# A change to a kernel

A Trainium2 kernel in raw Bass. Each change is traced through the code before it is run; then its result is given, and at the end why.

## The inputs

From the reference program:

~~~python
D_MODEL = 1024
BATCH = 1
SEQ = 512
DEPTH = 2
N_MIXERS = 4
D_FF = 2816
NORM_EPS = 1e-6
N_SUBLAYERS = 3
N_ADA = 3 * N_SUBLAYERS
POOL_WINDOWS = (2, 4, 8, 16)
POOL_GROUP = D_MODEL // len(POOL_WINDOWS)
POOL_MAX_W = max(POOL_WINDOWS)
FOX_HEADS = 16
FOX_HEAD_DIM = D_MODEL // FOX_HEADS
FOX_BLOCK = 128
S5_GROUP = 16
S5_GROUPS = D_MODEL // S5_GROUP
S5_STATE = 64
S5_DT_MIN = 1e-3
S5_DT_MAX = 1e-1
CONV_WIDTH = 3
LAYERS_PER_MIXER = tuple(len(range(m, DEPTH, N_MIXERS)) for m in range(N_MIXERS))
HEAD_DIM = 64
A_HEADS = 8
B_HEADS = 4
DILATED_CONFIGS = ((128, 1), (512, 4), (2048, 16))
MAX_WINDOW = 2048
Q_BLOCK = 128
A_WIDTH = A_HEADS * HEAD_DIM
B_QK_WIDTH = B_HEADS * 2 * HEAD_DIM
B_V_WIDTH = B_HEADS * 2 * HEAD_DIM
ATTN_IN = 3 * A_WIDTH + 2 * B_QK_WIDTH + B_V_WIDTH
ATTN_OUT = A_WIDTH + B_V_WIDTH
ATTN_SPLITS = (A_WIDTH, 2 * A_WIDTH, 3 * A_WIDTH, 3 * A_WIDTH + B_QK_WIDTH, 3 * A_WIDTH + 2 * B_QK_WIDTH)
LRU_WIDTH = D_MODEL
LRU_BLOCKS = 8
def setup_inputs(seed=0):
    out = dict(first_inputs(seed))
    for name, value in second_inputs(seed + 1).items():
        if name != "x":
            out[name + "_2"] = value
    return out
def setup_inputs(seed=0):
    import zlib
    import numpy as np
    out = dict(_drawn_inputs(seed))
    spreads = {}
    factors = {'norm_g': 3.893,
     'pool_scale': 3.228,
     'fox_q_gain': 8.0,
     'fox_k_gain': 8.0,
     'attn_norm_2': 3.626,
     'a_q_norm_2': 32.708,
     'a_k_norm_2': 40.372,
     'b_q_norm_2': 7.292,
     'b_k_norm_2': 7.352,
     'b_sub_norm_2': 157.857,
     'b_lam_q1_2': 32.448,
     'b_lam_k1_2': 200.0,
     'rec_norm_2': 20.439,
     'rec_conv_b_2': 13.783,
     'rec_gate_a_b_2': 58.646,
     'rec_gate_x_b_2': 57.278,
     'ffn_norm_2': 18.45,
     'ffn_conv_b_2': 31.924}
    for name, (base, spread) in spreads.items():
        noise = np.random.default_rng([zlib.crc32(name.encode()), seed]).standard_normal(out[name].shape)
        drawn = base * np.exp(spread * noise) if base else spread * noise
        out[name] = __import__('jax').numpy.asarray(drawn.astype(out[name].dtype))
    for name, factor in factors.items():
        out[name] = (out[name] * factor).astype(out[name].dtype)
    return out
~~~

## The kernel

This version passes the check below. Parts that the changes do not touch are left out, as marked.

~~~python
from contextlib import ExitStack
import numpy as np
import concourse.bass as bass
from concourse import mybir
F32, F32R, BF16, I32 = mybir.dt.float32, mybir.dt.float32r, mybir.dt.bfloat16, mybir.dt.int32
ALU = mybir.AluOpType
ACT = mybir.ActivationFunctionType
S, D, KT = 512, 1024, 8
DFF, FFN2 = 2816, 3072
NSUB = 6
ADA = 3 * D
EPS = 1e-6
RING = 4
HEADS, HD = 16, 64
MASKED = -1e30
RSQRT_SEED = float(0x5F3759DF)
SEG = [0, 128, 384, 768, 1280]
QORDER = (0, 2, 1, 3)
SUM_SLOT, LAST_SLOT = 3, 2
PIECE = 768
NPIECE = ADA // PIECE
LOG1P = [1 / 3, 1 / 5, 1 / 7, 1 / 9, 1 / 11, 1 / 13, 1 / 15]
_COLS = [("c", KT), ("adab", NSUB * 24), ("ng", NSUB * KT), ("pscale", KT), ("attn_norm", KT), ("rec_norm", KT),
# ... lines 24 to 26 left out
COL, NCOL = {}, 0
# ... lines 28 to 53 left out
        st = dict(f, kind=kind, **at)
        plan.append(st)
        add = dict(c=0, g=0, n=0, x=0, e=0, cv=0, q=0, a=0, o=0)
# ... lines 57 to 82 left out
    for st, after in zip(plan, plan[1:] + [None]):
        st["next"] = after if after is not None and after["kind"] == "norm" else None
    return plan, at["c"]
def chunks_to(nt, t):
    return ((t + 1) * nt + 7) // 8
def build(nc, A, out, upto=None):
    plan, NCH = make_plan(upto)
    ctx = ExitStack()
    with ctx:
        def sb(name, shape, dt=F32, at=None):
            return (at or ctx).enter_context(nc.sbuf_tensor(name, shape, dt))
        def sem(name):
            return ctx.enter_context(nc.semaphore(name))
# ... lines 96 to 98 left out
        X = sb("X", [128, KT, S])
        HH = sb("HH", [128, KT, S], F32R)
        HL = sb("HL", [128, KT, S], F32R)
        with ExitStack() as hidden:
            AH = sb("AH", [128, 12, S], F32R, hidden)
            AL = sb("AL", [128, 12, S], F32R, hidden)
# ... lines 105 to 107 left out
        with ExitStack() as temps:
            WK = sb("WK", [128, 4, S], F32, temps)
            SG = sb("SG", [128, 2, S], F32, temps)
            PR = sb("PR", [128, 2, S], F32, temps)
            HT = sb("HT", [128, 2, S], F32, temps)
            DIAG = sb("DIAG", [128, 4, 128], F32, temps)
            PADS = sb("PADS", [128, 2, S + 16], F32, temps)
        SP_ = sb("SP_", [128, 2, 1280])
        PTS = sb("PTS", [128, 10, 128])
        TB = sb("TB", [128, 2, 1280])
        sb("spare", [128, 288])
        par = sb("par", [128, NCOL])
        ident = sb("ident", [128, 128])
        identb = sb("identb", [128, 128], BF16)
        maskb = sb("maskb", [128, 128], BF16)
# ... lines 123 to 130 left out
        gains = sb("gains", [128, 8])
        NM = sb("NM", [128, 2, 4])
        Z = sb("Z", [128, 4, 4])
        rz = sb("rz", [128, 2, 4])
        QB = arena[:, 0:4096].rearrange("p (k t) -> p k t", k=KT)
        KB = arena[:, 4096:8192].rearrange("p (k t) -> p k t", k=KT)
        VB = arena[:, 8192:12288].rearrange("p (k c) -> p k c", k=4)
        XIN = QB.rearrange("p k t -> p (k t)").rearrange("p (a c) -> p a c", a=4)
        ADA0 = arena[:, 4096:12288].rearrange("p (a c) -> p a c", a=4)
        OT = acc[:, 0, 0:512].rearrange("p (q w) -> p q w", q=4)
        OTMP = acc[:, 0, 512:1024].rearrange("p (q w) -> p q w", q=4)
        GG = acc[:, :, :].rearrange("p a c -> p (a c)")[:, 0:4096].rearrange("p (k t) -> p k t", k=KT)
        RT = acc[:, :, :].rearrange("p a c -> p (a c)")[:, 4096:6144].rearrange("p (k t) -> p k t", k=4)
        def state(t):
            o = (4096 if t < 4 else 10240) + 512 * (t % 4)
            return arena[:, o:o + 512]
        PS = [ctx.enter_context(nc.psum_tensor(f"PS{i}", [128, 4, 512], F32)) for i in range(2)]
        def bank(b):
            return PS[b // 4][:, b % 4, :]
        negcum = nc.dram_tensor("negcum", (HEADS, S), F32, kind="Internal").ap()
        raw_full = [sem(f"raw_full{r}") for r in range(RING)]
        hi_done, lo_done, chunk_used, bank_free = sem("hi_done"), sem("lo_done"), sem("chunk_used"), sem("bank_free")
# ... lines 153 to 160 left out
                                                         sem("vec_step"), sem("act_step"))
        gate_act, act_hi, a_ready, conv_base, tap_done, prod = (sem("gate_act"), sem("act_hi"), sem("a_ready"),
                                                                sem("conv_base"), sem("tap_done"), sem("prod"))
        qk_square, qk_stat, qk_var, qk_root, qk_done = (sem("qk_square"), sem("qk_stat"), sem("qk_var"),
                                                        sem("qk_root"), sem("qk_done"))
        f_neg, f_exp, cum_done, cum_out = sem("f_neg"), sem("f_exp"), sem("cum_done"), sem("cum_out")
        bias_in = [sem("bias_in0"), sem("bias_in1")]
        score_done, s_ready, p_ready, tr_done, pt_act, pt_vec = (sem("score_done"), sem("s_ready"), sem("p_ready"),
                                                                 sem("tr_done"), sem("pt_act"), sem("pt_vec"))
        pv_done, o_norm, o_turned, o_hi, o_ready = (sem("pv_done"), sem("o_norm"), sem("o_turned"), sem("o_hi"),
                                                    sem("o_ready"))
# ... lines 172 to 179 left out
        def P(name, i=0, n=1):
            c = COL[name] + i
            return par[:, c:c + n]
        def attn_scales(fox):
            return [0, 0, 1, 1] if fox else [2, 3, 4, 5]
        def qk_dst(fox, i):
            if fox:
                return (QB if i < 2 else KB)[:, 4 * (i % 2):4 * (i % 2) + 4, :]
            return (QB if i % 2 == 0 else KB)[:, 4 * (i // 2):4 * (i // 2) + 4, :]
# ... lines 189 to 200 left out
            def load(c, slot):
                sp.dma_start(raw[:, slot, :], A["stream"][c, :, :]).then_inc(raw_full[slot], 16)
# ... lines 203 to 218 left out
        def _(pl):
# ... lines 220 to 225 left out
            def load_piece(m):
                if m >= 2:
                    pl.wait_ge(pool_step, 2 * (m - 1))
                s, k, c, n = pieces[m]
                layer, sub = s // 3, s % 3
                pl.dma_start(piece[:, m % 2, 0:n], A["ada_w"][layer, k * 128:(k + 1) * 128, sub * ADA + c:sub * ADA + c + n])\
                    .then_inc(piece_in[m % 2], 16)
# ... lines 233 to 250 left out
            for st in plan:
                if st["kind"] == "attend":
                    if st["fox"]:
                        pl.wait_ge(cum_done, 1)
                        pl.dma_start(negcum, HT[0:HEADS, 0, :]).then_inc(cum_out, 16)
                        pl.wait_ge(cum_out, 16)
                    for h in range(HEADS):
                        a = st["a"] + h
                        if h >= 2:
                            pl.wait_ge(s_ready, 4 * (a - 1))
                        elif h == 0:
                            pl.wait_ge(qk_done, 2 * (st["q"]))
                            pl.wait_ge(bank_free, st["g"])
                        if st["fox"]:
                            pl.dma_start(TB[:, a % 2, 0:S], negcum[h:h + 1, :].broadcast_to((128, S)))\
                                .then_inc(bias_in[a % 2], 16)
                        else:
                            hh = h if h < 8 else 8 + (h - 8) // 2
                            pl.dma_start(TB[:, a % 2, :], A["alibi"][hh, :, :]).then_inc(bias_in[a % 2], 16)
                if st["kind"] == "rec":
                    for b in range(KT):
                        pl.wait_ge(gates_done, b + 1)
                        pl.wait_ge(rc_ready, b + 1)
                        if b >= 1:
# ... lines 275 to 280 left out
        def _(act):
            at = dict(split=0)
            F = nc.scalar.activation
            def split(c, dc=0):
                r = c % RING
                act.wait_ge(raw_full[r], dc * 4 + 16 * (c // RING + 1))
                if c >= RING:
                    act.wait_ge(chunk_used, dc + (c + 1 - RING))
                F(wh[:, r, :], raw[:, r, :], ACT.Copy).then_inc(hi_done, 1)
            def split_until(n):
                while at["split"] < min(n, NCH):
                    split(at["split"])
                    at["split"] += 1
            def split_loop(n, dc):
                for c in range(at["split"], at["split"] + n):
                    split(c, dc)
# ... lines 297 to 304 left out
            def square(nm, k):
                n = nm["n"]
                if k % 4 < 3:
                    act.wait_ge(x_ready, nm["x"] - 6 + (k // 4) * 3 + k % 4 + 1)
                else:
                    act.wait_ge(bank_free, nm["g"] - 1 + k // 4)
                if 3 <= k <= 6:
                    act.wait_ge(sq_added, 6 * n + k - 2)
                slot = SUM_SLOT if k == 0 else LAST_SLOT if k == 7 else (k - 1) % 2
                F(WK[:, slot, :], X[:, k, :], ACT.Square).then_inc(sq_ready, 1)
            def tilewise_tail(st, c, nt):
                nm = st["next"]
                for t in range(4):
                    split_until(c + chunks_to(nt, t) + RING - 1)
                    if nm:
                        for k in (range(4) if t == 0 else ()):
                            square(nm, k)
                        square(nm, 4 + t)
                split_until(c + nt // 2 + RING)
            def hidden_group(st, e, g, c_end, cv, j, dt, it):
                act.wait_ge(chunk_used, c_end + it * 8)
                if st["conv"] is None:
                    F(SG[:, :, :], PS[g % 2][:, 0:2, :], ACT.Silu).then_inc(gate_act, 1)
                else:
                    for t in range(4):
                        col = COL["ffnconv"] + ((st["conv"] * 12 + j) * 4 + t) * 4
                        if isinstance(it, int):
                            w2, b = par[:, col + 2:col + 3], par[:, col + 3:col + 4]
                        else:
                            w2 = par[:, bass.ds(it * 32 + (col + 2), 1)]
                            b = par[:, bass.ds(it * 32 + (col + 3), 1)]
                        F(WK[:, t, :], PS[g % 2][:, t, :], ACT.Identity, bias=b, scale=w2).then_inc(conv_base, 1)
                    act.wait_ge(bank_free, g + 1 + it * 2)
                    F(SG[:, :, :], WK[:, 0:2, :], ACT.Gelu_apprx_tanh).then_inc(gate_act, 1)
                if st["conv"] is None:
                    act.wait_ge(bank_free, g + 1 + it * 2)
                else:
                    act.wait_ge(prod, cv + 1 + it * 2)
                dst = AH[:, dt:dt + 2, :] if isinstance(dt, int) else AH[:, bass.ds(dt, 2), :]
                F(dst, PR[:, :, :], ACT.Copy).then_inc(act_hi, 1)
            for st in plan:
# ... lines 346 to 396 left out
                elif kind == "attproj":
# ... lines 398 to 403 left out
                    for i in range(4):
# ... lines 405 to 414 left out
                        for p in range(2):
                            if p == 0:
                                act.wait_ge(qk_var, q + 1)
                            else:
                                act.wait_ge(bank_free, g + 1)
                            F(PR[:, :, :], SG[:, :, :], ACT.Abs_reciprocal_sqrt).then_inc(qk_root, 1)
                            split_until(c_end + RING + 2 + p)
                            if p == 0 or i == 3:
                                act.wait_ge(qk_done, 2 * q + p + 1)
                        c, g = c_end, g + 1
                    for i in range(2):
                        c += 4
                        split_until(c + RING)
                elif kind == "attend":
                    a0 = st["a"]
                    for i in range(HEADS + 3):
                        a = a0 + i
                        if i >= 3 and (i - 3) % 2 == 1:
                            pair = (i - 3) // 2
                            act.wait_ge(o_turned, a0 // 2 + pair + 1)
                            scale = 1.0 if (st["fox"] or pair < 4) else gains[:, 6:7]
                            F(HH[:, pair, :], bank(7), ACT.Copy, scale=scale).then_inc(o_hi, 1)
                        if i < HEADS:
                            for m, qt in enumerate(QORDER):
                                act.wait_ge(s_ready, 4 * a + m + 1)
                                if m == 0 and i >= 4:
                                    act.wait_ge(o_norm, a - 3)
                                seg = SP_[:, a % 2, SEG[qt]:SEG[qt + 1]]
                                F(seg, seg, ACT.Exp, bias=NM[:, a % 2, qt:qt + 1], scale=-1.0,
                                  accum_out=Z[:, a % 4, qt:qt + 1]).then_inc(p_ready, 1)
                        if 1 <= i <= HEADS:
                            act.wait_ge(tr_done, 3 * (a - 1) + 1)
                            if i >= 2 or a0 > 0:
                                act.wait_ge(pv_done, a - 1)
                            F(PTS[:, 0:4, :], bank(3), ACT.Copy).then_inc(pt_act, 1)
                elif kind == "rec":
                    c0, g0 = c, g
                    for i in range(2):
                        split_until(c + 4 + RING)
                        act.wait_ge(chunk_used, c + 4)
                        for t in range(4):
                            col = COL["recconv"] + (4 * i + t) * 5
# ... lines 457 to 499 left out
        def _(dve):
            at = dict(split=0, step=0)
            TT, TS, STT = nc.vector.tensor_tensor, nc.vector.tensor_scalar, nc.vector.scalar_tensor_tensor
            def link(ins):
                at["step"] += 1
                ins.then_inc(vec_step, 1)
                dve.wait_ge(vec_step, at["step"])
            def split(c, dc=0):
                r = c % RING
                dve.wait_ge(hi_done, dc + (c + 1))
                TT(wl[:, r, :], raw[:, r, :], wh[:, r, :].bitcast(F32), ALU.subtract).then_inc(lo_done, 1)
            def split_until(n):
                while at["split"] < min(n, NCH):
                    split(at["split"])
                    at["split"] += 1
            def rsqrt(y, v, t, last=None):
                link(TS(y.bitcast(I32), v.bitcast(I32), -0.5, RSQRT_SEED, ALU.mult, ALU.add))
                for i in range(3):
                    link(TT(t, v, y, ALU.mult))
                    link(STT(t, t, -0.5, y, ALU.mult, ALU.mult))
                    ins = STT(y, t, 1.5, y, ALU.add, ALU.mult)
                    if i == 2 and last is not None:
                        ins.then_inc(last, 1)
                    else:
                        link(ins)
            def log1p_half(w, e, z, p):
                link(TS(z, e, 2.0, None, ALU.add))
                link(nc.vector.reciprocal(z, z))
                link(TT(w, e, z, ALU.mult))
                link(TT(z, w, w, ALU.mult))
                link(TS(p, z, LOG1P[-1], None, ALU.mult))
                for cc in LOG1P[-2::-1]:
                    link(STT(p, p, cc, z, ALU.add, ALU.mult))
                link(STT(w, p, 1.0, w, ALU.add, ALU.mult))
# ... lines 534 to 554 left out
            def add_out(st, g, c_end, first, gate):
                dve.wait_ge(chunk_used, c_end)
                for t in range(4):
                    k = first + t
                    x, p = X[:, k, :], PS[g % 2][:, t, :]
                    if gate is None:
                        ins = TT(x, p, x, ALU.add)
                    else:
                        ins = STT(x, p, gate[:, k:k + 1], x, ALU.mult, ALU.add)
                    ins.then_inc(x_ready if t < 3 else bank_free, 1)
            def add_square(nm, k):
                dve.wait_ge(sq_ready, 8 * nm["n"] + k + 1)
                if k > 1:
                    dve.wait_ge(sq_added, 6 * nm["n"] + k - 1)
                TT(WK[:, SUM_SLOT, :], WK[:, SUM_SLOT, :], WK[:, (k - 1) % 2, :], ALU.add).then_inc(sq_added, 1)
# ... lines 570 to 602 left out
                        if t < 3:
                            add_square(nm, k)
                split_until(c + nt // 2 + RING)
            def hidden_group(st, e, g, cv, j, dt, it):
                dve.wait_ge(a_ready, e + 1 + it * 2)
                if st["conv"] is None:
                    dve.wait_ge(gate_act, e + 1 + it * 2)
                    TT(PR[:, :, :], SG[:, :, :], PS[g % 2][:, 2:4, :], ALU.mult).then_inc(bank_free, 1)
                else:
                    for tap in (1, 0):
                        sh = 2 - tap
                        for t in range(4):
                            col = COL["ffnconv"] + ((st["conv"] * 12 + j) * 4 + t) * 4 + tap
                            w = par[:, col:col + 1] if isinstance(it, int) else par[:, bass.ds(it * 32 + col, 1)]
                            dve.wait_ge(conv_base if tap else tap_done, 4 * cv + t + 1 + it * 8)
                            y = WK[:, t, sh:S]
                            ins = STT(y, PS[g % 2][:, t, 0:S - sh], w, y, ALU.mult, ALU.add)
                            if tap:
                                ins.then_inc(tap_done, 1)
                            elif t == 3:
                                ins.then_inc(bank_free, 1)
                    dve.wait_ge(gate_act, e + 1 + it * 2)
                    TT(PR[:, :, :], SG[:, :, :], WK[:, 2:4, :], ALU.mult).then_inc(prod, 1)
                dve.wait_ge(act_hi, e + 1 + it * 2)
                dst, hi = ((AL[:, dt:dt + 2, :], AH[:, dt:dt + 2, :]) if isinstance(dt, int) else
                           (AL[:, bass.ds(dt, 2), :], AH[:, bass.ds(dt, 2), :]))
                TT(dst, PR[:, :, :], hi.bitcast(F32), ALU.subtract).then_inc(a_ready, 1)
            for st in plan:
# ... lines 631 to 732 left out
                elif kind == "attproj":
# ... lines 734 to 749 left out
                    for i in range(4):
# ... lines 751 to 755 left out
                        for p in range(2):
# ... lines 757 to 764 left out
                            d = dst[:, 2 * p:2 * p + 2, :]
                            STT(d, d, gain, t, ALU.mult, ALU.mult).then_inc(qk_done, 1)
                            split_until(c + RING + 2 + p)
                        g += 1
                    for i in range(2):
                        c += 4
                        split_until(c + RING)
                        dve.wait_ge(chunk_used, c)
                        nc.vector.tensor_copy(VB[:, :, 512 * i:512 * i + 512], PS[g % 2][:, :, :]).then_inc(bank_free, 1)
                        g += 1
                elif kind == "attend":
                    a0, fox = st["a"], st["fox"]
                    for i in range(HEADS + 3):
                        a = a0 + i
                        if i < HEADS:
                            dve.wait_ge(bias_in[a % 2], 16 * (a // 2 + 1))
                            if i >= 2:
                                dve.wait_ge(tr_done, 3 * (a - 1))
                            for bk, qts in ((0, (0, 2)), (1, (1,)), (2, (3,))):
                                dve.wait_ge(score_done, 3 * a + bk + 1)
                                for qt in qts:
                                    w = 128 * (qt + 1)
                                    o = 128 if qt == 2 else 0
                                    bias = TB[:, a % 2, 0:w] if fox else TB[:, a % 2, SEG[qt]:SEG[qt + 1]]
                                    nc.vector.tensor_tensor_reduce(
                                        SP_[:, a % 2, SEG[qt]:SEG[qt + 1]], bank(bk)[:, o:o + w], bias, -1.0, 3e38,
                                        ALU.add, ALU.min, NM[:, a % 2, qt:qt + 1]).then_inc(s_ready, 1)
                        if 2 <= i <= HEADS + 1:
                            b = a - 2
                            h = i - 2
                            wide = not fox and h >= 8
                            W = 128 if wide else 64
                            o = OT[:, :, :] if wide else OT[:, :, 64 * (h % 2):64 * (h % 2) + 64]
                            pv = bank(6)[:, 0:4 * W].rearrange("p (q w) -> p q w", q=4)
                            dve.wait_ge(p_ready, 4 * b + 4)
                            if b >= 1:
                                dve.wait_ge(o_norm, b)
                            link(nc.vector.reciprocal(rz[:, 0, :], Z[:, b % 4, :]))
                            if wide and h % 2:
# ... lines 804 to 819 left out
                            else:
                                ins = TT(o, pv, rb, ALU.mult).then_inc(o_norm, 1)
                                if wide:
                                    dve.wait_ge(o_norm, b + 1)
                        if i >= 3 and (i - 3) % 2 == 1:
                            pair = (i - 3) // 2
                            dve.wait_ge(o_hi, a0 // 2 + pair + 1)
                            hh = HH[:, pair, :].bitcast(F32)
                            if fox or pair < 4:
                                ins = TT(HL[:, pair, :], bank(7), hh, ALU.subtract)
                            else:
                                ins = STT(HL[:, pair, :], bank(7), gains[:, 6:7], hh, ALU.mult, ALU.subtract)
                            ins.then_inc(o_ready if pair < KT - 1 else bank_free, 1)
                        if 1 <= i <= HEADS:
                            dve.wait_ge(tr_done, 3 * a)
                            if i >= 2 or a0 > 0:
                                dve.wait_ge(pv_done, a - 1)
                            nc.vector.tensor_copy(PTS[:, 4:8, :], bank(4))
                            nc.vector.tensor_copy(PTS[:, 8:10, :], bank(5)[:, 0:256]).then_inc(pt_vec, 1)
                elif kind == "rec":
                    c0 = c
                    for i in range(2):
# ... lines 842 to 862 left out
                    for t in range(KT):
                        if t % 2 == 0:
                            split_until(c0 + 8 + RING + t // 2)
                        T, R, RA = RT[:, 1, :], RT[:, 2, :], SG[:, 0, :]
# ... lines 867 to 894 left out
        def _(pe):
            MM = nc.tensor.matmul
# ... lines 897 to 913 left out
            def group(c, g, n, tiles, ready=None, inserts=None, dc=0, dg=0, swap=False):
                if g >= 2:
                    pe.wait_ge(bank_free, dg + (g - 1))
                for k in range(n):
                    if ready:
                        for s_, v in ready(k):
                            pe.wait_ge(s_, v)
                    unit(c + k // 2, k % 2, g, lambda j: tiles(k, j), k == 0, k == n - 1, dc, swap)
                    if inserts and k in inserts:
                        inserts[k]()
            def ada_sums(nm, i0, i1, g=None):
                s = nm["s"]
                if s == 0 and i0 == 0:
                    pe.wait_ge(ada0_step, KT)
                else:
                    pe.wait_ge(ada_ready, s + 1)
                for i in range(i0, i1):
                    mm = MM(PS[(nm["g"] if g is None else g) % 2][:, 1, i:i + 1], acc[:, s % 2, 128 * i:128 * i + 128], ones[:, 0:1],
                            start=True, stop=True)
                if i1 in (16, 24):
                    mm.then_inc(ada_sum, 1)
            def square_sums(nm, slot):
                if slot == SUM_SLOT:
                    pe.wait_ge(sq_added, 6 * nm["n"] + 6)
                else:
                    pe.wait_ge(sq_ready, 8 * nm["n"] + 8)
                for a in range(4):
                    mm = MM(PS[nm["g"] % 2][:, 0, a:a + 1], WK[:, slot, 128 * a:128 * a + 128], ones[:, 0:1],
                            start=(slot == SUM_SLOT and a == 0), stop=(slot == LAST_SLOT), skip_group_check=True)
                if slot == LAST_SLOT:
                    mm.then_inc(sq_used, 1)
            def tilewise(st, c, g, nt, operand):
                nm = st["next"]
                pe.wait_ge(bank_free, g - 1)
                for b in range(4 * nt):
# ... lines 949 to 961 left out
                    if b % 8 == 7:
                        mm.then_inc(chunk_used, 1)
                if nm and nt == 2:
                    square_sums(nm, SUM_SLOT)
            def h_tile(k, j):
                return HH[:, k, :], HL[:, k, :]
            def a_tile(k, j):
                return AH[:, k, :], AL[:, k, :]
            pe.wait_ge(par_in, 64)
            pe.wait_ge(const_done, 3)
            for st in plan:
# ... lines 973 to 1027 left out
                elif kind == "attproj":
                    q, pend = st["q"], []
                    def stat(gq, t, idx):
                        def go():
                            pe.wait_ge(qk_square, idx + 1)
                            MM(PS[gq % 2][:, t, :], bones[:, :], WK[:, t, :], start=True, stop=True).then_inc(qk_stat, 1)
                        return go
# ... lines 1035 to 1048 left out
                    for i in range(6):
                        ready = h_ready_at if i == 0 and not st["fox"] else None
                        if i < 4:
                            group(c, g, KT, h_tile, ready, inserts)
                            inserts = {2 + t: stat(g, t, 4 * (q + i) + t) for t in range(4)}
                        else:
                            group(c, g, KT, lambda k, j: (HH[:, k, 128 * j:128 * j + 128], HL[:, k, 128 * j:128 * j + 128]),
                                  None, inserts, swap=True)
                            inserts = None
                        c, g = c + 4, g + 1
                elif kind == "attend":
                    a0, fox = st["a"], st["fox"]
                    pe.wait_ge(bank_free, g)
                    pe.wait_ge(qk_done, 2 * st["q"])
                    blocks = [(qt, kt) for qt in QORDER for kt in range(qt + 1)]
                    for i in range(HEADS + 3):
                        a = a0 + i
                        if i < HEADS:
                            h = i
                            p0 = 64 * (h % 2)
                            qs, ks = QB[p0:p0 + 64, h // 2, :], KB[p0:p0 + 64, h // 2, :]
                            if i >= 1:
                                pe.wait_ge(s_ready, 4 * a)
                            for bk, qts in ((0, (0, 2)), (1, (1,)), (2, (3,))):
                                for qt in qts:
                                    w, o = 128 * (qt + 1), (128 if qt == 2 else 0)
                                    mm = MM(bank(bk)[:, o:o + w], qs[:, 128 * qt:128 * qt + 128], ks[:, 0:w],
                                            start=True, stop=not fox, skip_group_check=True)
                                    if fox:
                                        mm = MM(bank(bk)[:, o + w - 128:o + w], identb[:, :], maskb[:, :],
                                                start=False, stop=True, skip_group_check=True)
                                mm.then_inc(score_done, 1)
                        if i >= 3 and (i - 3) % 2 == 1:
                            pair = (i - 3) // 2
                            pe.wait_ge(o_norm, a0 + 2 * pair + 2)
                            if pair >= 1:
                                pe.wait_ge(o_ready, st["o"] + pair)
                            for qt in range(4):
                                mm = nc.tensor.transpose(bank(7)[:, 128 * qt:128 * qt + 128], OT[:, qt, :], ident[:, :])
                            mm.then_inc(o_turned, 1)
                        if 2 <= i <= HEADS + 1:
                            b, h = a - 2, i - 2
                            wide = not fox and h >= 8
                            W = 128 if wide else 64
                            col = 512 + 128 * ((h - 8) // 2) if wide else 64 * h
                            pe.wait_ge(pt_act, b + 1)
                            pe.wait_ge(pt_vec, b + 1)
                            if b >= 1:
                                pe.wait_ge(o_norm, b)
                            for m, (qt, kt) in enumerate(blocks):
                                mm = MM(bank(6)[:, W * qt:W * qt + W], PTS[:, m, :], VB[:, kt, col:col + W],
                                        start=(kt == 0), stop=(kt == qt), skip_group_check=True)
                            mm.then_inc(pv_done, 1)
                        if 1 <= i <= HEADS:
                            b = a - 1
                            if b >= 1:
                                pe.wait_ge(pt_act, b)
                                pe.wait_ge(pt_vec, b)
                            for m, (qt, kt) in enumerate(blocks):
                                if kt == 0:
                                    pe.wait_ge(p_ready, 4 * b + QORDER.index(qt) + 1)
                                mm = nc.tensor.transpose(bank(3 + m // 4)[:, 128 * (m % 4):128 * (m % 4) + 128],
                                                         SP_[:, b % 2, SEG[qt] + 128 * kt:SEG[qt] + 128 * kt + 128],
                                                         ident[:, :])
                                if m in (3, 7, 9):
                                    mm.then_inc(tr_done, 1)
                elif kind == "project":
                    if st["src"] == "attend":
                        ga = g - 1
                        def ready(k):
                            if k == KT - 1 or g % 2 == 1:
                                return [(bank_free, ga + 1)]
                            return [(o_ready, st["o"] - (KT - 1) + k + 1)]
                    else:
                        def ready(k):
                            return [(o_ready, st["o"] - KT + k + 1)]
# ... lines 1125 to 1148 left out
def _pack(inp):
    f = {k: np.asarray(v) for k, v in inp.items()}
    units = []
    def rows(w, k):
        return w[128 * k:128 * k + 128]
    def dense(w, cols):
        for c in cols:
            for k in range(w.shape[0] // 128):
                units.append(rows(w, k)[:, c:c + 512])
    def tilewise(w, c):
        nk = w.shape[0] // 128
        blocks = [rows(w, k)[:, c + 128 * j:c + 128 * j + 128] for j in range(4) for k in range(nk)]
        for i in range(0, len(blocks), 4):
            units.append(np.concatenate(blocks[i:i + 4], 1))
    def project(w):
        dense(w, (0,))
        tilewise(w, 512)
# ... lines 1166 to 1210 left out
    def put(name, a):
        a = np.asarray(a)
        par[:a.shape[0], COL[name]:COL[name] + a.shape[1]] = a
    def cols(v):
        return np.asarray(v).reshape(-1, 128).T
# ... lines 1216 to 1222 left out
    for n_, k_ in (("fq", "fox_q_gain"), ("fk", "fox_k_gain"), ("aq", "a_q_norm_2"), ("ak", "a_k_norm_2"),
                   ("bq", "b_q_norm_2"), ("bk", "b_k_norm_2")):
        put(n_, cols(np.tile(f[k_][0], 2)))
# ... lines 1226 to 1243 left out
    ident = np.eye(128, dtype=np.float32)
# ... lines 1245 to 1254 left out
        for qt in range(4):
            alibi[h, :, SEG[qt]:SEG[qt + 1]] = b[128 * qt:128 * qt + 128, 0:128 * (qt + 1)]
    return ident, mask, bones, alibi
def kernel(**inputs):
# ... lines 1259 to 1261 left out
    ident, mask, bones, alibi = _tables()
# ... lines 1263 to 1265 left out
    A = {n: nc.dram_tensor("in_" + n, a.shape, mybir.dt.from_np(a.dtype), kind="ExternalInput").ap() for n, a in arrays.items()}
    out = nc.dram_tensor("out", (1, S, D), F32, kind="ExternalOutput").ap()
# ... lines 1268 to 1271 left out
~~~

## The check

Each version is built for the chip and then run in the instruction-level simulator with its race detector on. The run must end, and the outputs must be finite and agree with the reference within bounds. A version can fail by a data race, a semaphore race, a deadlock, NaN or inf, wrong values, a read of memory that it has not written, or a refusal by the build. The simulator fills memory that was never written with NaN and refuses most reads of bytes that still belong to an earlier tile.

## Change 1, to the kernel above

~~~diff
--- before.py
+++ after.py
@@ -110,12 +110,11 @@
             SG = sb("SG", [128, 2, S], F32, temps)
             PR = sb("PR", [128, 2, S], F32, temps)
             HT = sb("HT", [128, 2, S], F32, temps)
-            DIAG = sb("DIAG", [128, 4, 128], F32, temps)
             PADS = sb("PADS", [128, 2, S + 16], F32, temps)
+            sb("spare", [128, 224], F32, temps)
         SP_ = sb("SP_", [128, 2, 1280])
         PTS = sb("PTS", [128, 10, 128])
         TB = sb("TB", [128, 2, 1280])
-        sb("spare", [128, 288])
         par = sb("par", [128, NCOL])
         ident = sb("ident", [128, 128])
         identb = sb("identb", [128, 128], BF16)
@@ -145,8 +144,8 @@
             o = (4096 if t < 4 else 10240) + 512 * (t % 4)
             return arena[:, o:o + 512]
         PS = [ctx.enter_context(nc.psum_tensor(f"PS{i}", [128, 4, 512], F32)) for i in range(2)]
-        def bank(b):
-            return PS[b // 4][:, b % 4, :]
+        def attend_bank(b, g):
+            return PS[(g + b // 4) % 2][:, b % 4, :]
         negcum = nc.dram_tensor("negcum", (HEADS, S), F32, kind="Internal").ap()
         raw_full = [sem(f"raw_full{r}") for r in range(RING)]
         hi_done, lo_done, chunk_used, bank_free = sem("hi_done"), sem("lo_done"), sem("chunk_used"), sem("bank_free")
@@ -161,8 +160,8 @@
                                                          sem("vec_step"), sem("act_step"))
         gate_act, act_hi, a_ready, conv_base, tap_done, prod = (sem("gate_act"), sem("act_hi"), sem("a_ready"),
                                                                 sem("conv_base"), sem("tap_done"), sem("prod"))
-        qk_square, qk_stat, qk_var, qk_root, qk_done = (sem("qk_square"), sem("qk_stat"), sem("qk_var"),
-                                                        sem("qk_root"), sem("qk_done"))
+        qk_square, qk_stat, qk_var, qk_root, qk_done, v_half = (sem("qk_square"), sem("qk_stat"), sem("qk_var"),
+                                                        sem("qk_root"), sem("qk_done"), sem("v_half"))
         f_neg, f_exp, cum_done, cum_out = sem("f_neg"), sem("f_exp"), sem("cum_done"), sem("cum_out")
         bias_in = [sem("bias_in0"), sem("bias_in1")]
         score_done, s_ready, p_ready, tr_done, pt_act, pt_vec = (sem("score_done"), sem("s_ready"), sem("p_ready"),
@@ -260,7 +259,6 @@
                             pl.wait_ge(s_ready, 4 * (a - 1))
                         elif h == 0:
                             pl.wait_ge(qk_done, 2 * (st["q"]))
-                            pl.wait_ge(bank_free, st["g"])
                         if st["fox"]:
                             pl.dma_start(TB[:, a % 2, 0:S], negcum[h:h + 1, :].broadcast_to((128, S)))\
                                 .then_inc(bias_in[a % 2], 16)
@@ -321,6 +319,14 @@
                             square(nm, k)
                         square(nm, 4 + t)
                 split_until(c + nt // 2 + RING)
+            def head_exp(a, i):
+                for m, qt in enumerate(QORDER):
+                    act.wait_ge(s_ready, 4 * a + m + 1)
+                    if m == 0 and i >= 4:
+                        act.wait_ge(o_norm, a - 3)
+                    seg = SP_[:, a % 2, SEG[qt]:SEG[qt + 1]]
+                    F(seg, seg, ACT.Exp, bias=NM[:, a % 2, qt:qt + 1], scale=-1.0,
+                      accum_out=Z[:, a % 4, qt:qt + 1]).then_inc(p_ready, 1)
             def hidden_group(st, e, g, c_end, cv, j, dt, it):
                 act.wait_ge(chunk_used, c_end + it * 8)
                 if st["conv"] is None:
@@ -422,9 +428,12 @@
                             if p == 0 or i == 3:
                                 act.wait_ge(qk_done, 2 * q + p + 1)
                         c, g = c_end, g + 1
-                    for i in range(2):
-                        c += 4
-                        split_until(c + RING)
+                    split_until(c + 4 + RING)
+                    head_exp(st["a"], 0)
+                    split_until(c + 8 + RING - 1)
+                    act.wait_ge(chunk_used, c + 8)
+                    F(VB[:, 2:4, 512:1024], PS[(g + 1) % 2][:, 2:4, :], ACT.Copy).then_inc(v_half, 1)
+                    split_until(c + 8 + RING)
                 elif kind == "attend":
                     a0 = st["a"]
                     for i in range(HEADS + 3):
@@ -433,20 +442,14 @@
                             pair = (i - 3) // 2
                             act.wait_ge(o_turned, a0 // 2 + pair + 1)
                             scale = 1.0 if (st["fox"] or pair < 4) else gains[:, 6:7]
-                            F(HH[:, pair, :], bank(7), ACT.Copy, scale=scale).then_inc(o_hi, 1)
-                        if i < HEADS:
-                            for m, qt in enumerate(QORDER):
-                                act.wait_ge(s_ready, 4 * a + m + 1)
-                                if m == 0 and i >= 4:
-                                    act.wait_ge(o_norm, a - 3)
-                                seg = SP_[:, a % 2, SEG[qt]:SEG[qt + 1]]
-                                F(seg, seg, ACT.Exp, bias=NM[:, a % 2, qt:qt + 1], scale=-1.0,
-                                  accum_out=Z[:, a % 4, qt:qt + 1]).then_inc(p_ready, 1)
+                            F(HH[:, pair, :], attend_bank(3, g), ACT.Copy, scale=scale).then_inc(o_hi, 1)
+                        if 1 <= i < HEADS:
+                            head_exp(a, i)
                         if 1 <= i <= HEADS:
                             act.wait_ge(tr_done, 3 * (a - 1) + 1)
                             if i >= 2 or a0 > 0:
                                 act.wait_ge(pv_done, a - 1)
-                            F(PTS[:, 0:4, :], bank(3), ACT.Copy).then_inc(pt_act, 1)
+                            F(PTS[:, 0:4, :], attend_bank(4, g), ACT.Copy).then_inc(pt_act, 1)
                 elif kind == "rec":
                     c0, g0 = c, g
                     for i in range(2):
@@ -603,6 +606,18 @@
                         if t < 3:
                             add_square(nm, k)
                 split_until(c + nt // 2 + RING)
+            def head_scores(a, i, fox, g):
+                dve.wait_ge(bias_in[a % 2], 16 * (a // 2 + 1))
+                if i >= 2:
+                    dve.wait_ge(tr_done, 3 * (a - 1))
+                for bk, qts in ((0, (0, 2)), (1, (1,)), (2, (3,))):
+                    dve.wait_ge(score_done, 3 * a + bk + 1)
+                    for qt in qts:
+                        w, o = 128 * (qt + 1), (128 if qt == 2 else 0)
+                        bias = TB[:, a % 2, 0:w] if fox else TB[:, a % 2, SEG[qt]:SEG[qt + 1]]
+                        nc.vector.tensor_tensor_reduce(
+                            SP_[:, a % 2, SEG[qt]:SEG[qt + 1]], attend_bank(bk, g)[:, o:o + w], bias, -1.0, 3e38,
+                            ALU.add, ALU.min, NM[:, a % 2, qt:qt + 1]).then_inc(s_ready, 1)
             def hidden_group(st, e, g, cv, j, dt, it):
                 dve.wait_ge(a_ready, e + 1 + it * 2)
                 if st["conv"] is None:
@@ -766,36 +781,30 @@
                             STT(d, d, gain, t, ALU.mult, ALU.mult).then_inc(qk_done, 1)
                             split_until(c + RING + 2 + p)
                         g += 1
-                    for i in range(2):
-                        c += 4
-                        split_until(c + RING)
-                        dve.wait_ge(chunk_used, c)
-                        nc.vector.tensor_copy(VB[:, :, 512 * i:512 * i + 512], PS[g % 2][:, :, :]).then_inc(bank_free, 1)
-                        g += 1
+                    split_until(c + 4 + RING - 1)
+                    dve.wait_ge(chunk_used, c + 4)
+                    nc.vector.tensor_copy(VB[:, :, 0:512], PS[g % 2][:, :, :]).then_inc(bank_free, 1)
+                    split_until(c + 4 + RING)
+                    head_scores(st["a"], 0, st["fox"], g + 2)
+                    split_until(c + 8 + RING - 1)
+                    dve.wait_ge(chunk_used, c + 8)
+                    nc.vector.tensor_copy(VB[:, 0:2, 512:1024], PS[(g + 1) % 2][:, 0:2, :])
+                    dve.wait_ge(v_half, 1 if st["fox"] else 2)
+                    dve.sem_inc(bank_free, 1)
+                    split_until(c + 8 + RING)
                 elif kind == "attend":
                     a0, fox = st["a"], st["fox"]
                     for i in range(HEADS + 3):
                         a = a0 + i
-                        if i < HEADS:
-                            dve.wait_ge(bias_in[a % 2], 16 * (a // 2 + 1))
-                            if i >= 2:
-                                dve.wait_ge(tr_done, 3 * (a - 1))
-                            for bk, qts in ((0, (0, 2)), (1, (1,)), (2, (3,))):
-                                dve.wait_ge(score_done, 3 * a + bk + 1)
-                                for qt in qts:
-                                    w = 128 * (qt + 1)
-                                    o = 128 if qt == 2 else 0
-                                    bias = TB[:, a % 2, 0:w] if fox else TB[:, a % 2, SEG[qt]:SEG[qt + 1]]
-                                    nc.vector.tensor_tensor_reduce(
-                                        SP_[:, a % 2, SEG[qt]:SEG[qt + 1]], bank(bk)[:, o:o + w], bias, -1.0, 3e38,
-                                        ALU.add, ALU.min, NM[:, a % 2, qt:qt + 1]).then_inc(s_ready, 1)
+                        if 1 <= i < HEADS:
+                            head_scores(a, i, fox, g)
                         if 2 <= i <= HEADS + 1:
                             b = a - 2
                             h = i - 2
                             wide = not fox and h >= 8
                             W = 128 if wide else 64
                             o = OT[:, :, :] if wide else OT[:, :, 64 * (h % 2):64 * (h % 2) + 64]
-                            pv = bank(6)[:, 0:4 * W].rearrange("p (q w) -> p q w", q=4)
+                            pv = attend_bank(7, g)[:, 0:4 * W].rearrange("p (q w) -> p q w", q=4)
                             dve.wait_ge(p_ready, 4 * b + 4)
                             if b >= 1:
                                 dve.wait_ge(o_norm, b)
@@ -826,16 +835,16 @@
                             dve.wait_ge(o_hi, a0 // 2 + pair + 1)
                             hh = HH[:, pair, :].bitcast(F32)
                             if fox or pair < 4:
-                                ins = TT(HL[:, pair, :], bank(7), hh, ALU.subtract)
+                                ins = TT(HL[:, pair, :], attend_bank(3, g), hh, ALU.subtract)
                             else:
-                                ins = STT(HL[:, pair, :], bank(7), gains[:, 6:7], hh, ALU.mult, ALU.subtract)
+                                ins = STT(HL[:, pair, :], attend_bank(3, g), gains[:, 6:7], hh, ALU.mult, ALU.subtract)
                             ins.then_inc(o_ready if pair < KT - 1 else bank_free, 1)
                         if 1 <= i <= HEADS:
                             dve.wait_ge(tr_done, 3 * a)
                             if i >= 2 or a0 > 0:
                                 dve.wait_ge(pv_done, a - 1)
-                            nc.vector.tensor_copy(PTS[:, 4:8, :], bank(4))
-                            nc.vector.tensor_copy(PTS[:, 8:10, :], bank(5)[:, 0:256]).then_inc(pt_vec, 1)
+                            nc.vector.tensor_copy(PTS[:, 4:8, :], attend_bank(5, g))
+                            nc.vector.tensor_copy(PTS[:, 8:10, :], attend_bank(6, g)[:, 0:256]).then_inc(pt_vec, 1)
                 elif kind == "rec":
                     c0 = c
                     for i in range(2):
@@ -963,6 +972,19 @@
                         mm.then_inc(chunk_used, 1)
                 if nm and nt == 2:
                     square_sums(nm, SUM_SLOT)
+            def head_mms(h, fox, g):
+                p0 = 64 * (h % 2)
+                qs, ks = QB[p0:p0 + 64, h // 2, :], KB[p0:p0 + 64, h // 2, :]
+                for bk, qts in ((0, (0, 2)), (1, (1,)), (2, (3,))):
+                    for qt in qts:
+                        w, o = 128 * (qt + 1), (128 if qt == 2 else 0)
+                        dst = attend_bank(bk, g)
+                        mm = MM(dst[:, o:o + w], qs[:, 128 * qt:128 * qt + 128], ks[:, 0:w],
+                                start=True, stop=not fox, skip_group_check=True)
+                        if fox:
+                            mm = MM(dst[:, o + w - 128:o + w], identb[:, :], maskb[:, :],
+                                    start=False, stop=True, skip_group_check=True)
+                    mm.then_inc(score_done, 1)
             def h_tile(k, j):
                 return HH[:, k, :], HL[:, k, :]
             def a_tile(k, j):
@@ -1052,6 +1074,12 @@
                             group(c, g, KT, h_tile, ready, inserts)
                             inserts = {2 + t: stat(g, t, 4 * (q + i) + t) for t in range(4)}
                         else:
+                            if i == 5:
+                                def first_scores(fox=st["fox"], g=g, q=st["q"]):
+                                    pe.wait_ge(bank_free, g)
+                                    pe.wait_ge(qk_done, 2 * q + 8)
+                                    head_mms(0, fox, g + 1)
+                                inserts = {3: first_scores}
                             group(c, g, KT, lambda k, j: (HH[:, k, 128 * j:128 * j + 128], HL[:, k, 128 * j:128 * j + 128]),
                                   None, inserts, swap=True)
                             inserts = None
@@ -1059,32 +1087,19 @@
                 elif kind == "attend":
                     a0, fox = st["a"], st["fox"]
                     pe.wait_ge(bank_free, g)
-                    pe.wait_ge(qk_done, 2 * st["q"])
                     blocks = [(qt, kt) for qt in QORDER for kt in range(qt + 1)]
                     for i in range(HEADS + 3):
                         a = a0 + i
-                        if i < HEADS:
-                            h = i
-                            p0 = 64 * (h % 2)
-                            qs, ks = QB[p0:p0 + 64, h // 2, :], KB[p0:p0 + 64, h // 2, :]
-                            if i >= 1:
-                                pe.wait_ge(s_ready, 4 * a)
-                            for bk, qts in ((0, (0, 2)), (1, (1,)), (2, (3,))):
-                                for qt in qts:
-                                    w, o = 128 * (qt + 1), (128 if qt == 2 else 0)
-                                    mm = MM(bank(bk)[:, o:o + w], qs[:, 128 * qt:128 * qt + 128], ks[:, 0:w],
-                                            start=True, stop=not fox, skip_group_check=True)
-                                    if fox:
-                                        mm = MM(bank(bk)[:, o + w - 128:o + w], identb[:, :], maskb[:, :],
-                                                start=False, stop=True, skip_group_check=True)
-                                mm.then_inc(score_done, 1)
+                        if 1 <= i < HEADS:
+                            pe.wait_ge(s_ready, 4 * a)
+                            head_mms(i, fox, g)
                         if i >= 3 and (i - 3) % 2 == 1:
                             pair = (i - 3) // 2
                             pe.wait_ge(o_norm, a0 + 2 * pair + 2)
                             if pair >= 1:
                                 pe.wait_ge(o_ready, st["o"] + pair)
                             for qt in range(4):
-                                mm = nc.tensor.transpose(bank(7)[:, 128 * qt:128 * qt + 128], OT[:, qt, :], ident[:, :])
+                                mm = nc.tensor.transpose(attend_bank(3, g)[:, 128 * qt:128 * qt + 128], OT[:, qt, :], ident[:, :])
                             mm.then_inc(o_turned, 1)
                         if 2 <= i <= HEADS + 1:
                             b, h = a - 2, i - 2
@@ -1096,7 +1111,7 @@
                             if b >= 1:
                                 pe.wait_ge(o_norm, b)
                             for m, (qt, kt) in enumerate(blocks):
-                                mm = MM(bank(6)[:, W * qt:W * qt + W], PTS[:, m, :], VB[:, kt, col:col + W],
+                                mm = MM(attend_bank(7, g)[:, W * qt:W * qt + W], PTS[:, m, :], VB[:, kt, col:col + W],
                                         start=(kt == 0), stop=(kt == qt), skip_group_check=True)
                             mm.then_inc(pv_done, 1)
                         if 1 <= i <= HEADS:
@@ -1107,7 +1122,7 @@
                             for m, (qt, kt) in enumerate(blocks):
                                 if kt == 0:
                                     pe.wait_ge(p_ready, 4 * b + QORDER.index(qt) + 1)
-                                mm = nc.tensor.transpose(bank(3 + m // 4)[:, 128 * (m % 4):128 * (m % 4) + 128],
+                                mm = nc.tensor.transpose(attend_bank(4 + m // 4, g)[:, 128 * (m % 4):128 * (m % 4) + 128],
                                                          SP_[:, b % 2, SEG[qt] + 128 * kt:SEG[qt] + 128 * kt + 128],
                                                          ident[:, :])
                                 if m in (3, 7, 9):
@@ -1116,7 +1131,7 @@
                     if st["src"] == "attend":
                         ga = g - 1
                         def ready(k):
-                            if k == KT - 1 or g % 2 == 1:
+                            if k == KT - 1:
                                 return [(bank_free, ga + 1)]
                             return [(o_ready, st["o"] - (KT - 1) + k + 1)]
                     else:
~~~

### Trace

1. The hunks, in the order of the diff.
   - SBUF: `DIAG` and the outer `spare` go; a 224-float `spare` joins `temps`.
   - `bank(b)` becomes `attend_bank(b, g)` = `PS[(g + b//4) % 2]`, bank b%4.
   - Semaphore `v_half` is added.
   - Pool: the `bank_free` wait before the first bias load goes.
   - ACT: `head_exp` is factored out. Head 0 moves into attproj, and ACT copies `VB[:, 2:4, 512:1024]`. Attend uses indices 3 and 4 for the turned and first transpose banks.
   - DVE: `head_scores` is factored out. Head 0 moves before the second V copy, which shrinks to `VB[:, 0:2, ...]`, followed by `wait_ge(v_half)` and `sem_inc(bank_free, 1)`. Attend uses banks 7, 3, 5 and 6.
   - PE: `head_mms` is factored out. Head 0 is inserted at k=3 of group i=5; attend loses the `qk_done` wait and i=0 scores. `ready` loses its parity clause.

2. SBUF overlay. `temps` closes before `SP_`, so the later tensors reuse its space.
   - Before, in floats: 2048+1024+1024+1024+512+1056 = 6688, against 2560+1280+2560+288 = 6688.
   - After: 2048+1024+1024+1024+1056+224 = 6400, against 2560+1280+2560 = 6400. `par` still begins past the whole overlay.
   - `PADS` now starts at 5120, and `TB` covers 3840 to 6400, that is, the tail of `PR`, then `HT`, `PADS` and the new `spare`.
   - No printed line uses `DIAG` or the old `bank` after the change; left-out lines cannot be judged.

3. Is `g` the same in every place? Call attproj's first q/k group G.
   - PE at i=5 has g=G+5 and passes g+1=G+6.
   - DVE after four groups has g=G+4 and passes g+2=G+6.
   - Attend has G+6: its old wait `bank_free >= g` asks for six freed groups.
   - ACT after its loop has g=G+4, so `PS[(g+1)%2]` is group G+5.
   - The old ACT branch never advanced g over the V groups, which fits g being taken from `st`. The indices agree.

4. Can head 0's scores hit a live PSUM bank? They write banks 0 to 2 of `PS[(G+6)%2]`, the tensor of group G+4. `first_scores` waits `bank_free >= G+5`, reached by the increment on the V0 copy. Group G+5 accumulates in the other tensor. The `qk_done >= 2*q + 8` wait covers all four q/k groups at two each. Both hazards close there.

5. Does head 0 overwrite live temps?
   - `SP_[:, 0, :]` is floats 0 to 1280, inside `WK`. The stat matmuls reading `WK` precede `qk_stat` and hence the last `qk_done`; the scores come after that.
   - `TB[:, 0]` is 3840 to 5120. The tail of `PR` feeds the last STT, whose completion is `qk_done`, and Pool still waits `qk_done`.
   - In the fox case, `HT` is read by the `negcum` DMA, which Pool waits for through `cum_out >= 16`. `TB[:, 1]` follows the same waits on that queue.
   The dropped Pool wait leaves no printed conflict.

6. Can the new order deadlock? Let C be the first chunk of group G+5.
   - ACT does `split_until(c + 4 + RING)`, so chunks through C+3 are high-split before `head_exp`. DVE does the same before `head_scores`.
   - PE reaches k=3 with only C and C+1 needed. Scores run, DVE raises `s_ready` four times, and ACT does four exps.
   - PE finishes with C+2 and C+3. ACT then splits C+4 to C+6, the last needing `chunk_used >= C+3`, and waits C+4.
   - DVE waits `v_half`, which ACT raises independently of that wait. No cycle appears.
   - `v_half` is 1 for the fox layer and 2 for the other, matching one increment per attproj.

7. Attend with rotated banks.
   - Head 1: PE waits `s_ready >= 4*(a0+1)` before overwriting the scores. Middle head i=8: transposes of head 7 wait on `pt_act` and `pt_vec`, and PV of head 6 waits `o_norm`.
   - Last: i=17 does PV of head 15; i=18 turns pair 7 after `o_norm >= a0+16`.
   - The following project group writes `PS[(G+7)%2]`, the tensor of transposes and PV. Those reads are finished by `pt_act`, `pt_vec` and `o_norm`. The turned bank sits in the other tensor, so removing the parity clause is sound; k=7 and the next group wait for `bank_free`.

8. The split V copy. DVE reads banks 0 and 1 of `PS[(G+5)%2]` and ACT banks 2 and 3: different banks and disjoint halves of `VB`. ACT's copy carries `.then_inc(v_half, 1)`, so its completion is tracked.

9. Is DVE's own half tracked? `nc.vector.tensor_copy(VB[:, 0:2, 512:1024], PS[(g + 1) % 2][:, 0:2, :])` has no increment. The next lines are `dve.wait_ge(v_half, ...)` and `dve.sem_inc(bank_free, 1)`.
   - `v_half` reports only ACT's copy, which can end first.
   - `sem_inc` is a stand-alone semaphore operation. The Trainium skill's PSUM page puts semaphore ops among sequencer-only instructions, which wait for prior instructions to be dispatched, not completed, and says that an increment on such an instruction is no completion signal.
   - So `bank_free` can reach G+6 while DVE still reads banks 0 and 1 and writes `VB`.

10. Does another wait rescue it?
   - PE at attend start waits `bank_free >= g`. At i=1 it waits `s_ready` for head 0, raised before this copy. Transposes wait `p_ready >= 4*b + ...`, from head 0's exps, also independent of it.
   - They then write `attend_bank(4, g)` and `attend_bank(5, g)`, that is, banks 0 and 1 of `PS[(G+7)%2]` = `PS[(G+5)%2]`: the banks that the copy reads.
   - DVE's later increments, such as `s_ready` for head 1, would imply the copy, but the transposes of head 0 do not wait for them.
   - PV at i=2 reads `VB` after `pt_vec`, incremented by a later DVE copy, so the `VB` read is ordered. The PSUM overwrite is not.
   The old code put `.then_inc(bank_free, 1)` on the copy itself. This gap stays open.

11. Weighing. Layout, bank rotation, chunk flow and early scores close. The one open fault is the untracked DVE read of `PS[(G+5)%2]` banks 0 and 1 against PE's first transposes, in both attention layers. The missing order exists on every run, though actual overlap depends on timing. The forecast is a data race report; the main doubt is whether the simulator treats the stand-alone increment as following the engine's completion.

Verdict before the run: it fails with a data race (chance of passing: 30 in 100).

### Result

The version failed with a data race.

~~~text
PsumBankConflict: PSUM bank conflict (core 0): PE WRITE(PS0) and the earlier DVE READ(PS0) both use PSUM bank 0, partitions 0-31, and nothing orders them: the earlier instruction is DVE instruction #695 and engine PE is only synchronized with DVE instructions through #691.
Prior Instruction I-6080 : DVE TensorCopy wait:S[chunk_used]>=225 out=[dt.float32@arena_set+8704:[[12288, 128], [1024, 2], [1, 512]]] in=[dt.float32@PS0_set:[[2048, 128], [1, 1024]]] 
Current Instruction I-13481 :  PE Matmult wait:S[p_ready]>=1 out=[dt.float32@PS0_set:[[2048, 128], [1, 128]]] in=[dt.float32@ident_set:[[128, 128], [1, 128]], dt.float32@SP__set:[[2560, 128], [1, 128]]] start_tensor_calc=True stop_tensor_calc=True is_transpose=True tile_size=(128, 128) tile_position=(0, 0) 
~~~

## Trying a fix

Steps 9 and 10 found this. DVE #695 is the uncounted copy reading `PS0`; PE is ordered only through #691 when head 0's transpose writes bank 0. In this fix the copy itself raises `bank_free`, and PE also waits for ACT's half through `v_half`, which keeps both halves free to overlap.

~~~diff
--- before.py
+++ after.py
@@ -789,7 +789,5 @@
                     split_until(c + 8 + RING - 1)
                     dve.wait_ge(chunk_used, c + 8)
-                    nc.vector.tensor_copy(VB[:, 0:2, 512:1024], PS[(g + 1) % 2][:, 0:2, :])
-                    dve.wait_ge(v_half, 1 if st["fox"] else 2)
-                    dve.sem_inc(bank_free, 1)
+                    nc.vector.tensor_copy(VB[:, 0:2, 512:1024], PS[(g + 1) % 2][:, 0:2, :]).then_inc(bank_free, 1)
                     split_until(c + 8 + RING)
                 elif kind == "attend":
@@ -1088,4 +1086,5 @@
                     a0, fox = st["a"], st["fox"]
                     pe.wait_ge(bank_free, g)
+                    pe.wait_ge(v_half, 1 if fox else 2)
                     blocks = [(qt, kt) for qt in QORDER for kt in range(qt + 1)]
                     for i in range(HEADS + 3):
~~~

At attend start PE waits for `bank_free >= g`, now raised by the finished DVE copy, and for ACT's copy through `v_half`, so both reads precede the transposes and PV. Counts stay one per attention layer on `v_half` and one per group on `bank_free`. ACT needs nothing from attend to finish its half, so no cycle forms. The remaining risk is a second fault in the overlay or in left-out lines that the stop at this message hid. Chance of passing: 85 in 100.

The patched version passed the check.

The run confirms that counting DVE's copy on `bank_free` and ACT's on `v_half` clears the message; the patched version was not run on a chip. The patch cures the fault and keeps the two halves free to overlap. It gives up a `bank_free` count that covers both halves: PE now needs two waits before attend. No run tested either hunk alone, so neither is proven by itself.

## Why change 1 failed

The deciding rule is in the Trainium skill's PSUM page and agrees with the message: a sequencer-only increment waits for dispatch, not completion. Before the change, one DVE copy read all four banks of the second V group and carried `.then_inc(bank_free, 1)` itself, so PE's wait at attend start covered the whole read.

A chip is exposed too: an overlap of the two engines in one bank raises `PSUM_COLLISION` and can corrupt the read. Whether they overlap in time was not run.

The trace in hindsight. The forecast of a data race was right. Steps 9 and 10 decided it, and both hold. The result settles step 11's doubt: the simulator does not let the stand-alone increment stand for the copy's completion. Step 5's use of the `PR` tail, the `WK` ordering around the stat matmuls and step 3's source of ACT's `g` rest partly on left-out lines. The patched version keeps those parts unchanged and passes.

To carry over. When a stand-alone increment reports engine work, such as a copy split between two engines, check that each part, the issuing engine's own included, is ordered by its completion before its bank is reused. An increment on the instruction itself that is waited for does this, and so does one on a drain behind it. Then look for the first write to the freed PSUM bank that no other wait orders.
